# A change to a kernel

A Trainium2 kernel in raw Bass. Each change is traced through the code before it is run; then its result is given, and at the end why.

## The inputs

From the reference program:

~~~python
D_MODEL = 1024
BATCH = 1
SEQ = 512
DEPTH = 2
GRID_W = 64
CTX_LEN = 256
HEAD_DIM = 64
N_HEADS_A = 8
N_KV_A = 2
N_HEADS_B = 8
N_KV_B = 2
BRANCH_WIDTH = 512
CONV_K = 3
WINDOW = 128
Q_BLOCK = 128
N_BRANCH = 3
N_EXPERTS = 16
EXPERT_HIDDEN = 1024
CAPACITY_FACTOR = 2
ROPE_BASE = 10000.0
EPS = 1e-6
NEG_INF = -1e30
KV_A = N_KV_A * HEAD_DIM
KV_B = N_KV_B * HEAD_DIM
KV_END = 2 * KV_A + 2 * KV_B
OFF_QA = KV_END
OFF_QB = OFF_QA + N_HEADS_A * HEAD_DIM
OFF_CONV = OFF_QB + N_HEADS_B * HEAD_DIM
OFF_GATE = OFF_CONV + 3 * BRANCH_WIDTH
PROJ_WIDTH = OFF_GATE + N_BRANCH * D_MODEL
DEPTH_2 = 1
A_HEAD_DIM = 64
A_HEADS_PER_GROUP = 4
A_GROUPS = ((128, 1), (512, 4), (2048, 16))
A_HEADS = A_HEADS_PER_GROUP * len(A_GROUPS)
A_WIDTH = A_HEADS * A_HEAD_DIM
A_OUT = A_HEADS_PER_GROUP * A_HEAD_DIM
A_ROT_DIM = A_HEAD_DIM // 4
A_ROPE_THETA = 500000.0
B_HEADS = 8
B_NOPE = 64
B_ROPE = 32
B_QK = B_NOPE + B_ROPE
B_V = 64
B_Q_RANK = 512
B_KV_RANK = 256
B_ROPE_THETA = 10000.0
def setup_inputs(seed=0):
    out = dict(first_inputs(seed))
    for name, value in second_inputs(seed + 1).items():
        if name != "x":
            out[name + "_2"] = value
    return out
def setup_inputs(seed=0):
    import zlib
    import numpy as np
    out = dict(_drawn_inputs(seed))
    spreads = {}
    factors = {'g_mix': 3.532,
     'g_ffn': 4.627,
     'qg_a': 8.0,
     'kg_a': 8.0,
     'qg_b': 8.0,
     'kg_b': 8.0,
     'sink_b': 8.0,
     'b_gate_2': 64.0,
     'mla_q_norm_2': 22.68,
     'norm_mix_pre_2': 6.072,
     'mla_kv_norm_2': 8.0,
     'w_o_a_2': 3.127,
     'norm_mix_post_2': 8.0,
     'norm_mlp_pre_2': 8.0,
     'norm_mlp_post_2': 21.702}
    for name, (base, spread) in spreads.items():
        noise = np.random.default_rng([zlib.crc32(name.encode()), seed]).standard_normal(out[name].shape)
        drawn = base * np.exp(spread * noise) if base else spread * noise
        out[name] = __import__('jax').numpy.asarray(drawn.astype(out[name].dtype))
    for name, factor in factors.items():
        out[name] = (out[name] * factor).astype(out[name].dtype)
    return out
~~~

## The kernel

This version passes the check below. Parts that the changes do not touch are left out, as marked.

~~~python
from contextlib import ExitStack
import numpy as np
import concourse.bass as bass
from concourse import mybir
F32 = mybir.dt.float32
BF16 = mybir.dt.bfloat16
F32R = mybir.dt.float32r
U32 = mybir.dt.uint32
ALU = mybir.AluOpType
ACT = mybir.ActivationFunctionType
AX = mybir.AxisListType.X
D = 1024
# ... lines 13 to 15 left out
KD = 8
# ... lines 17 to 58 left out
    at, off = {}, 0
    for n, a in parts.items():
        at[n] = (off, a.shape[1])
# ... lines 62 to 71 left out
    def up(self, stage, *name):
        self.n += 1
        assert self.settled or (stage, name) not in self.value
        self.value[stage, name] = self.n
        return self.sem, 1
    def at(self, stage, *name):
        return self.sem, self.value[stage, name] if self.settled else 1
class Banks:
    def __init__(self, tiles):
        self.tiles, self.of, self.held = tiles, {}, {}
# ... lines 82 to 84 left out
    def take(self, key, *freed):
        tile, when = self.queue.pop(0)
        self.queue.append((tile, freed))
        self.of[key] = tile
        return tile, when
    def in_order(self):
        at = {id(tile): n for n, tile in enumerate(self.tiles)}
        self.queue.sort(key=lambda x: at[id(x[0])])
    def hold(self, key, *freed):
        tile, when = self.queue.pop(0)
        self.held[key] = (tile, freed)
        self.of[key] = tile
# ... lines 97 to 100 left out
    def then_inc(self, sem, by):
        return self
    def wait_ge(self, sem, value):
        return self
    def matmul(self, *a, **k):
        return self
# ... lines 107 to 112 left out
    def wait_ge(self, sem, value):
        if self.counts.get(id(sem), 0) < value:
            self.counts[id(sem)] = value
            self.e.wait_ge(sem, value)
# ... lines 117 to 132 left out
        self.tensor_copy, self.tensor_reduce, self.reciprocal = e.tensor_copy, e.tensor_reduce, e.reciprocal
        self.max, self.match_replace, self.memset, self.stream_shuffle = e.max, e.match_replace, e.memset, e.stream_shuffle
        self.max_index, self.transpose = e.max_index, e.transpose
class Weights:
    def __init__(self, key, slots):
        self.key, self.slots = key, slots
        self.pieces, self.units, self.n, self.unit, self.plain, self.heads = [], [], 0, {}, {}, set()
    def split(self, name, cols, *pieces):
        first, size = self.n, 0
        for srcs, many in pieces:
# ... lines 143 to 145 left out
        self.unit[name] = len(self.units)
# ... lines 147 to 152 left out
class Slots:
    def __init__(self, aps, sems, once=0, first=None):
        self.aps, self.sems, self.count, self.n, self.turn = aps, sems, [0] * len(sems), 0, len(aps) - once
        self.first = first or range(len(aps))
# ... lines 157 to 175 left out
def build(nc, I, cst, cmask, crope, at, out):
    ctx = ExitStack()
    with ctx:
        def sb(name, cols, dt=F32):
            return ctx.enter_context(nc.sbuf_tensor(name, [128, cols], dt))
        def sem(name):
            return ctx.enter_context(nc.semaphore(name))
        arena_at = -(-nc.sbuf_base // 32) * 32
        arena = sb("arena", 4 * 6144)
        AR = lambda a, n: arena[:, a:a + n]
        XT = AR(0, 6144).rearrange("p (k t) -> p k t", k=KD)
        R1, R2 = 12288, 18432
        tmp_at = -(-nc.sbuf_base // 32) * 32
        tmp = sb("tmp", 5632)
        C = sb("consts", cst.shape[1])
        K = lambda n: C[:, at[n][0]:at[n][0] + at[n][1]]
        MB = sb("maskb", NMASK, BF16)
        ones = sb("ones", 128)
        PT = sb("PT", 256)
        mod = sb("mod", 2 * 96)
# ... lines 196 to 198 left out
        eps = sb("eps", 1)
        wr = sb("wr", 256)
        sm = sb("sm", 64)
        aff = sb("aff", 192)
        ring = sb("ring", KEPT * SLOT)
        rows = tmp[:, 4864:5120]
        whole = ctx.enter_context(nc.psum_tensor("ps", [128, 4096], F32))
        bank = Banks([whole[:, 1024 * i:1024 * i + 1024] for i in range(4)])
# ... lines 207 to 209 left out
        s_c, s_m, s_x, s_r, s_out, s_rows, s_sk, s_cr = (
            sem(n) for n in ("s_c", "s_m", "s_x", "s_r", "s_out", "s_rows", "s_sk", "s_cr"))
# ... lines 212 to 215 left out
        s_hs = sem("s_hs")
# ... lines 217 to 225 left out
        p_pt, p_xt, p_mod, p_modt, dn, p_bo, p_n, a_hd, a_sc, a_tr, a_pv, p_br, p_rt, p_xs, e_in, e_tr, e_dn, e_cb, p_out = signals(
            "p_pt", "p_xt", "p_mod", "p_modt", "dn", "p_bo", "p_n", "a_hd", "a_sc", "a_tr", "a_pv", "p_br", "p_rt", "p_xs",
            "e_in", "e_tr", "e_dn", "e_cb", "p_out")
        c_st, c_mod, hi, c_xh, c_ev, c_sq, c_ln, c_ex, n_sq, n_ln, n_rs, a_ex, a_pt, a_rb, g_sg, r_act, c_xs, e_si, e_y, c_out = signals(
            "c_st", "c_mod", "hi", "c_xh", "c_ev", "c_sq", "c_ln", "c_ex", "n_sq", "n_ln", "n_rs", "a_ex", "a_pt", "a_rb", "g_sg",
            "r_act", "c_xs", "e_si", "e_y", "c_out")
        d_st, d_mod, d_md, lo, d_y, d_xl, d_sw, d_z, d_s, d_o, d_cv, a_rm, a_ng, a_su, a_rc, a_tl, a_ov, d_wg, d_xo, r_dve, e_hb, e_ht, e_st, d_lz, d_ff, d_an, d_out = signals(
            "d_st", "d_mod", "d_md", "lo", "d_y", "d_xl", "d_sw", "d_z", "d_s", "d_o", "d_cv", "a_rm", "a_ng", "a_su", "a_rc", "a_tl", "a_ov",
            "d_wg", "d_xo", "r_dve", "e_hb", "e_ht", "e_st", "d_lz", "d_ff", "d_an", "d_out")
        l_rc, l_na, l_ma, l_an = signals("l_rc", "l_na", "l_ma", "l_an")
# ... lines 236 to 245 left out
        def select_memory(l):
# ... lines 247 to 251 left out
            m.rows = m.stack.enter_context(nc.sbuf_tensor(f"rows{l}", [128, 1024 * n], F32))[:, :].rearrange("p (c d) -> p c d", c=n)
            return m
        def expert_memory(l):
            m = Mem()
            m.stack = ctx.enter_context(ExitStack())
            if l:
                m.hbuf = AR(10240, 2048)
                m.stack.enter_context(nc.sbuf_tensor("early1", [128, EARLY[1] * SLOT], F32))
# ... lines 260 to 264 left out
            m.stack.enter_context(nc.sbuf_tensor("apart", [128, 512], F32))
# ... lines 266 to 273 left out
        with nc.sbuf_tensor("ada", [128, 12288], F32) as ada:
# ... lines 275 to 291 left out
        QUERIES, MERGED1, RING1, EARLY1, CONVOLVED, HALF_MERGED, VALUES, STRIPS = (0, 1), 2, (3, 4, 5), range(6, 12), (12, 13), 14, 15, 16
        identb = MB[:, MI:MI + 128]
        ident = K("ident")
# ... lines 295 to 297 left out
        modv = mod[:, :].rearrange("p (l j w) -> p l j w", l=2, w=2)
        A1v = A1[:, :].rearrange("p (l m k w) -> p l m k w", l=2, m=2, w=2)
        MR0 = TR = tmp[:, 3840:4352]
        ACC = [tmp[:, 4352 + 512 * i:4864 + 512 * i] for i in (0, 1)]
        RS = tmp[:, 5376:5632].rearrange("p (s q w b) -> p s q w b", s=2, q=4, w=2)
# ... lines 303 to 305 left out
        sqr = [tmp[:, i * 768:(i + 1) * 768] for i in range(2)]
        rst = tmp[:, 1536:2304]
        raw2 = [tmp[:, 2304 + i * 768:3072 + i * 768] for i in range(2)]
        work = [tmp[:, i * 768:(i + 1) * 768] for i in range(5)]
        stat = [sm[:, 8 * i:8 * i + 8] for i in range(8)]
        xload = AR(R1, 6144).rearrange("p (c d) -> p c d", c=6)
        QO = AR(6144, 6144).rearrange("p (c t) -> p c t", c=8)
        MG = AR(R1, 6144).rearrange("p (c t) -> p c t", c=8)
        OC = AR(R2, 3072).rearrange("p (c t) -> p c t", c=4)
        KT = AR(R2 + 3072, 1536).rearrange("p (c t) -> p c t", c=2)
        VT = AR(R2 + 4608, 1536).rearrange("p (c d) -> p c d", c=6)
        XS0 = AR(R1, 3072).rearrange("p (b k c) -> p b k c", b=4, k=8)
        XS1 = AR(R1, 4096).rearrange("p (b k c) -> p b k c", b=4, k=8)
# ... lines 319 to 322 left out
        qol, ocl, brh = (nc.alloc_sbuf_tensor_at(n, [128, c], F32R, offset=arena_at + 4 * o)[:, :].rearrange("p (c t) -> p c t", t=T0)
                         for n, o, c in (("qol", 6144, 6144), ("ocl", R2, 3072), ("brh", R2 + 3072, 3072)))
        GX = gx[:, :].rearrange("p (g t) -> p g t", g=8)
        YX = [[[y[:, 1024 * j:1024 * j + 1024] for j in (0, 1)] for y in ys] for ys in ((y0, y1), (y2, y3))]
        LISTS = [[AR(R2 + 768 * i, 768) for i in range(4)], [AR(10240 + 512 * i, 512) for i in range(4)]]
        affT = aff[:, 0:96].rearrange("p (t e) -> p t e", t=6)
        TAKE, PICK = aff[:, 96:112].bitcast(U32), aff[:, 112:144]
# ... lines 330 to 335 stand in the diff
               **{(0, k): ADA_L[:, 1024 * (k - 3):1024 * (k - 3) + 1024] for k in range(3, 8)},
               **{(1, k): AR(6144 + 1024 * k, 1024) for k in range(6)},
               **{(1, k): ADA_H[:, 3072 + 1024 * (k - 6):3072 + 1024 * (k - 6) + 1024] for k in (6, 7)}}
        ORDER = {0: [(0, k) for k in range(5)], 1: [(0, k) for k in range(5, 8)] + [(1, k) for k in range(6)], 2: [(1, 6), (1, 7)]}
        PARTS = ((0,), (1,))
        def ada_columns(h, k):
# ... lines 342 to 350 left out
        def spread(groups, slots):
            tasks = iter([(g, c) for g in groups for c in range(5)])
            return {slot: [x for _, x in zip(range(many), tasks)] for slot, many in slots}
# ... lines 354 to 454 left out
        for i, of in enumerate(ES[1].sems):
# ... lines 456 to 463 left out
        def halves_of(X, u):
            first, last, cols, size = X.units[u]
# ... lines 466 to 468 left out
        def split_pieces(X, u):
            first, last = X.units[u][:2]
# ... lines 471 to 480 left out
        def act_high(e, X, u, only=None):
# ... lines 482 to 484 left out
            for q, (s, srcs, many, kind, what, arrived) in split_pieces(X, u)[slice(None) if only is None else slice(only, only + 1)]:
# ... lines 486 to 489 left out
                e.activation(in_heads(X, u, m.WH[:, o:o + many]), heads_of(X, u, halves.aps[s], many), ACT.Copy).then_inc(*hi.up(X.key, q))
        def dve_low(e, X, u, only=None):
# ... lines 492 to 499 left out
        def sp_dense(e, X, before, between={}):
# ... lines 501 to 509 left out
        def pe_linear3(e, X, name, M, T, key, *freed, low=None):
# ... lines 511 to 523 left out
            i.then_inc(*dn.up(X.key, u))
        def pe_values3(e, X, name, chunks, low, key, *freed, behind=None):
# ... lines 526 to 534 left out
            first = X.units[u][0]
            for k in range(KD):
                if k % 4 == 0:
                    e.wait_ge(*lo.at(X.key, first + k // 4))
# ... lines 539 to 544 left out
                if k == 3:
                    i.then_inc(*dn.up(X.key, u, "half"))
                if behind and k < KD - 1:
                    behind(k)
            i.then_inc(*dn.up(X.key, u))
        def aside(t, c):
            return t[:, 2 * c:2 * c + 2, 512:768]
        def act_aside(e, X, what, src, c):
            m = MD[int(X.key[1])]
            e.activation(aside(m.XH, c), src[:, c, 0:NX].rearrange("p (h t) -> p h t", h=2), ACT.Copy).then_inc(*c_xh.up(X.key, what, c))
# ... lines 555 to 559 left out
        def pe_aside(e, X, name, what, M, kn, o, last, key, *freed):
# ... lines 561 to 572 left out
            if last:
                i.then_inc(*dn.up(X.key, u))
            else:
                i.then_inc(*p_br.up(X.key, "aside", name, o))
        def pe_mod(e, part, ks):
# ... lines 578 to 589 left out
            if ks[-1] == KD - 1:
                i.then_inc(*p_mod.up("mod", part))
        def act_mod(e, part):
            e.wait_ge(*p_mod.at("mod", part))
            for h in PARTS[part]:
                e.activation(MR0[:, 256 * h:256 * h + 256], bank.of["mod"][:, 512 * h:512 * h + 256], ACT.Copy).then_inc(*c_mod.up("mod", h))
        def pe_modt(e, part):
            ps = bank.of["mod"]
            for h in PARTS[part]:
                e.wait_ge(*c_mod.at("mod", h))
# ... lines 600 to 602 left out
                i.then_inc(*p_modt.up("mod", 0, h))
            if part == len(PARTS) - 1:
                bank.back("mod")
        def dve_mod(e, part):
            for h in PARTS[part]:
                e.wait_ge(*p_modt.at("mod", 0, h))
# ... lines 609 to 618 left out
        def dve_gain(e, pair, many=2):
# ... lines 620 to 635 left out
                        e.tensor_scalar(ACC[w], src, csv[:, 0, w:w + 1], None, ALU.mult).then_inc(*d_md.up("mod", g, k, w))
# ... lines 637 to 651 left out
        def pe_fold(e, pair):
# ... lines 653 to 658 left out
            sums = RS[:, pair % 2, :, 0:many].rearrange("p q w (k g) -> p g q w k", g=4)
# ... lines 660 to 670 left out
            e.tensor_tensor(o, ps, b.unsqueeze(3).broadcast_to([128, 4, 4, many]), ALU.add).then_inc(*d_mod.up("mod", pair, 1))
            if n2 != 1:
                dve_gain(e, pair, many)
        def act_square(e, stage, k, src, T, bufs, total=None, seen=lambda t: t):
# ... lines 675 to 696 left out
        def act_square_tail(e, stage, k, many, src, T, bufs, total, seen=lambda t: t):
# ... lines 698 to 724 left out
        def pe_total(e, stage, kn, T, total, last):
            pe_norm_take(e, stage)
            ps = bank.of["norm", stage]
            e.wait_ge(*l_na.at(stage, kn - 2))
            for a, b in segs(T):
                e.matmul(ps[:, a:b], ones[:, :], total[:, a:b], start=True, stop=False)
            e.wait_ge(*n_sq.at(stage, kn - 1))
            for a, b in segs(T):
                i = e.matmul(ps[:, a:b], ones[:, :], last[:, a:b], start=False, stop=True)
            i.then_inc(*p_n.up(stage, kn - 1))
        def act_rstd(e, stage, kn, T, n):
            r = rst[:, 0:T]
            e.wait_ge(*p_n.at(stage, kn - 1))
            e.activation(r, bank.of["norm", stage][:, 0:T], ACT.Ln, bias=eps[:, 0:1], scale=1.0 / n).then_inc(*n_ln.up(stage))
            e.wait_ge(*n_ln.at(stage))
            e.activation(r, r, ACT.Exp, scale=-0.5).then_inc(*n_rs.up(stage))
# ... lines 741 to 797 left out
            e.tensor_copy(PT[:, 0:128], bank.of["bias"][:, 0:128]).then_inc(*d_st.up("st", "bias"))
# ... lines 799 to 814 left out
                e.tensor_copy(PT[:, 128:256], bank.of["rows"][:, 0:128]).then_inc(*d_st.up("st", "PT"))
        def dve_masks(e):
            e.wait_ge(s_sink, 16)
            e.tensor_scalar(less[:, :], sink[:, :], -1.0, None, ALU.mult).then_inc(*d_st.up("st", "less"))
            e.wait_ge(s_m, 16)
            e.tensor_copy(MB[:, :], AR(R2, NMASK)).then_inc(*d_st.up("st", "mask"))
# ... lines 821 to 865 left out
        def act_split_mod(e, l, k):
            m, X = MD[l], WX[l]
            for w, (a, b) in enumerate(segs(T0)):
                e.wait_ge(*d_y.at(X.key, k, w))
                e.activation(m.XH[:, k, a:b], raw2[k % 2][:, a:b], ACT.Identity,
                             bias=mcol(l, 0, k, w)).then_inc(*c_xh.up(X.key, "mod", k, w))
# ... lines 872 to 919 left out
        def dve_rope(e, stage, n, T, M, sin, dst, lo_, normed, swap=SWAP16):
# ... lines 921 to 1069 left out
        def dve_soft(e, A, i):
# ... lines 1071 to 1077 left out
            if s["sink"] is None:
                e.tensor_scalar(ng, mx, -s["scale"], None, ALU.mult).then_inc(*a_ng.up(A.stage, i))
            else:
                f = lambda t: t if s["U"] == 2 else t.rearrange("p (g b) -> p g b", g=2)
                less, sk = s["sink"]
                e.scalar_tensor_tensor(out=f(ng), in0=f(mx), scalar=-s["scale"], in1=less, op0=ALU.mult, op1=ALU.min).then_inc(*a_ng.up(A.stage, i))
                e.wait_ge(*a_ng.at(A.stage, i))
                e.tensor_tensor(f(A.small(i, 3)), f(ng), sk, ALU.add).then_inc(*a_ng.up(A.stage, i, "sink"))
        def act_soft(e, A, i):
# ... lines 1087 to 1094 left out
            if s["sink"] is not None:
                e.wait_ge(*a_ng.at(A.stage, i, "sink"))
                e.activation(A.small(i, 3), A.small(i, 3), ACT.Exp).then_inc(*a_ex.up(A.stage, i, "sink"))
        def dve_sums(e, A, i):
# ... lines 1099 to 1103 left out
            e.reciprocal(A.small(i, 0), A.small(i, 2)).then_inc(*a_rc.up(A.stage, i))
# ... lines 1105 to 1117 left out
        def act_turn(e, A, i):
# ... lines 1119 to 1123 left out
            e.activation(dst, src, ACT.Copy).then_inc(*a_pt.up(A.stage, i))
# ... lines 1125 to 1134 left out
        def pe_product(e, A, g):
            pv = A.groups[g]["pv"]
            first = A.ends[g - 1] + 1 if g else 0
# ... lines 1138 to 1153 left out
        def act_product(e, A, g):
# ... lines 1155 to 1157 left out
            e.activation(whole_product, turned.of[A.stage, "o", g], ACT.Copy).then_inc(*a_rb.up(A.stage, g))
# ... lines 1159 to 1293 left out
        def act_branch0(e, br, c):
            e.activation(brh[:, c, :], branch_source(br)[:, c, :], ACT.Copy).then_inc(*c_xh.up("x0", br, c))
# ... lines 1296 to 1299 left out
        def pe_branch0(e, br, d, dd, freed):
# ... lines 1301 to 1313 left out
            if dd:
                i.then_inc(*dn.up("x0", u))
            else:
                i.then_inc(*p_br.up("x0", "aside", ("b", br, d), 0))
        def branched(l, br, d):
            if d % 2:
                return dn.at(f"x{l}", WX[l].unit["b", br, d])
            return p_br.at(f"x{l}", "aside", ("b", br, d + 1), 0)
        def pe_merge(e, l):
# ... lines 1323 to 1334 left out
                                continue
                            pe_aside(e, X, ("b", br, d), br, 128, 4, 128 * dd, dd, (X.key, "b", br, d - 1 + dd),
                                     d_wg.at(X.key, t - 1 + dd))
            for d in range(KD):
                pe_linear3(e, X, ("o", d), 128, T, (X.key, "o", d), d_xo.at(X.key, d), low=(lambda k: d_xl.at(X.key, "out", k)) if d == 0 else None)
                if ("o", d) in FOLDS[l]:
# ... lines 1341 to 1347 stand in the diff
            if 0 in blocks:
                ps, when = bank.hold((f"e{l}", "lgp"), r_dve.at(f"e{l}", "lgp"))
                for w in when:
                    e.wait_ge(*w)
                e.wait_ge(*r_dve.at(f"e{l}", "wr"))
            ps = bank.of[f"e{l}", "lgp"]
            e.wait_ge(*d_xo.at(WX[l].key, blocks[-1]))
            for k in blocks:
                for w, (a, b) in enumerate(segs(T)):
                    o = 128 * w + 16 * k
                    i = e.matmul(ps[32 * (k % 4):32 * (k % 4) + 32, a:b], RW[:, o:o + 32], XT[:, k, a:b],
                                 start=k < 4, stop=k > 3, skip_group_check=True)
            if 7 in blocks:
                i.then_inc(*p_rt.up(f"e{l}", "lgp"))
                bank.back((f"e{l}", "lgp"))
        def act_merge(e, l):
            X = WX[l]
            T = T0 if l == 0 else NX
            for br in range(3):
                if br:
                    e.wait_ge(*dn.at(X.key, X.unit["b", br - 1, 7]))
# ... lines 1369 to 1373 left out
                for d in range(KD):
                    t = 8 * br + d
                    act_high(e, X, X.unit["g", br, d] + 1)
                    e.wait_ge(*dn.at(X.key, X.unit["g", br, d]))
# ... lines 1378 to 1382 left out
            e.wait_ge(*dn.at(X.key, X.unit["g", 2, 7]))
            for d in range(KD):
                e.wait_ge(*(l_ma.at(X.key, 16 + d)))
                e.activation(MD[l].XH[:, d, 0:T], MG[:, d, 0:T], ACT.Copy).then_inc(*c_xh.up(X.key, "out", d))
            for d in range(KD):
                act_high(e, X, X.unit["o", d] + 1)
                if d:
                    e.wait_ge(*d_xo.at(X.key, d - 1))
# ... lines 1391 to 1397 stand in the diff
            def weigh(br, d):
                t = 8 * br + d
                g = work[t % 5][:, 0:T]
                e.wait_ge(*g_sg.at(X.key, t))
                e.wait_ge(*branched(l, br, d))
# ... lines 1403 to 1431 left out
            e.wait_ge(s_r, 32)
            e.wait_ge(*dn.at(X.key, X.unit["b", 2, 7]))
            e.memset(RW[:, 128 * many:128 * many + 16], 0.0).then_inc(*r_dve.up(f"e{l}", "wr0"))
            e.wait_ge(*d_mod.at("mod", 3 * l + 2, "A"))
            for w in range(many):
                e.tensor_tensor(RW[:, 128 * w:128 * w + 128].rearrange("p (k e) -> p k e", e=16), wrv[:, l],
                                A1v[:, l, 1, :, w:w + 1].broadcast_to([128, 8, 16]), ALU.mult).then_inc(
                                    *r_dve.up(f"e{l}", *(("wr",) if w == many - 1 else ("wr", w))))
            for d in range(KD):
                dve_low(e, X, X.unit["o", d] + 1)
                e.wait_ge(*dn.at(X.key, X.unit["o", d]))
                for w, (a, b) in enumerate(segs(T)):
                    e.scalar_tensor_tensor(out=XT[:, d, a:b], in0=bank.of[X.key, "o", d][:, a:b], scalar=mcol(l, 2, d, w), in1=XT[:, d, a:b],
                                           op0=ALU.mult, op1=ALU.add).then_inc(*d_xo.up(X.key, *((d,) if b == T else (d, "x"))))
                for task in TASKS[l].get(("o", d), []):
# ... lines 1447 to 1452 stand in the diff
            for br in (1, 2):
                for d in range(KD):
                    t = 8 * br + d
                    e.wait_ge(*d_wg.at(X.key, t))
                    if br == 2:
                        e.wait_ge(*l_ma.at(X.key, t - 8))
                    e.tensor_tensor(MG[:, d, 0:T], MG[:, d, 0:T], work[t % 5][:, 0:T], ALU.add).then_inc(*l_ma.up(X.key, t))
            for k in range(1, KD - 1):
                pool_square(e, f"f{l}", k, T, sqr, tmp[:, 2304:3072])
        def choice(l):
            ntc = 6 - 2 * l
            sides = [(0, 512, 64, 0, 4)] + ([] if l else [(512, 768, 32, 4, 6)])
            return f"e{l}", T0 if l == 0 else NX, ntc, sides
        def pe_choice(e, l):
            st, T, ntc, sides = choice(l)
            L_, (BEST, FOUND, INDEX) = LISTS[l], FOUNDS[l]
            m = ME[l]
            def rows(c):
                ps, when = bank.take((st, "h2", c), r_act.at(st, "h2", c))
                for w in when:
                    e.wait_ge(*w)
# ... lines 1474 to 1504 stand in the diff
            e.wait_ge(*r_dve.at(st, "mu"))
            for a, b, cap, c0, c1 in sides:
                r = 8 * c0
                for j in range((c1 - c0) // 2):
# ... lines 1509 to 1516 stand in the diff
            e.wait_ge(*r_dve.at(st, "index"))
            if l == 0:
                e.matmul(ps[0:64, 0:16], INDEX[0:16, :], ident[0:16, 0:16], start=True, stop=True, skip_group_check=True)
            for n, of in enumerate((INDEX, BEST)):
                for j in (0, 1):
                    i = e.matmul(ps[64 * j:64 * j + 64, 16 + 8 * n:24 + 8 * n], of[0:16, :], ident[0:16, j:16:2],
                                 start=n == 0 and (l == 1 or j == 1), stop=True, skip_group_check=True)
            if l == 0:
                e.matmul(ps[64:96, 512:528], INDEX[32:48, 0:32], ident[32:48, 32:48], start=True, stop=True, skip_group_check=True)
                for n, of in enumerate((INDEX, BEST)):
                    for h in (0, 1):
                        for x in (0, 1):
                            r = 64 * h + 32 * x
                            i = e.matmul(ps[r:r + 32, 528 + 8 * n:536 + 8 * n], of[32:48, 0:32], ident[32:48, 32 + x:48:2],
                                         start=n == 0 and r != 64, stop=True, skip_group_check=True)
            i.then_inc(*p_rt.up(st, "ix"))
# ... lines 1533 to 1540 left out
        def pe_rows(e, l, n, half=0):
# ... lines 1542 to 1553 left out
            for j in range(4 if l else 8):
                if l:
                    i = e.transpose(tile[:, 128 * j:128 * j + 128], block_of(1, MO[1].taken[:, n % 4], 4 * half + j), ident)
                else:
                    i = e.transpose(tile[:, 128 * j:128 * j + 96], block_of(0, MO[0].taken[0:96, n % 2], j), ident[0:96, 0:96])
            i.then_inc(*p_xs.up(st, n, half))
        def act_rows(e, l, n, half=0):
# ... lines 1561 to 1567 left out
            for k in range(4 * half, 4 * half + 4) if l else range(KD):
                if l:
                    e.activation(XS1[:, n % 4, k], tile[:, 128 * (k % 4):128 * (k % 4) + 128], ACT.Identity, bias=RS1[:, 8 + k:9 + k],
                                 scale=RS1[:, k:k + 1]).then_inc(*c_xs.up(st, n, k))
                    continue
                for w, (a, b) in enumerate(((0, 64), (64, 96))):
                    e.activation(XS0[:, n % 4, k, a:b], tile[:, 128 * k + a:128 * k + b], ACT.Identity, bias=mcol(0, 3, k, w),
                                 scale=A1v[:, 0, 1, k, w:w + 1]).then_inc(*c_xs.up(st, n, *((k,) if w else (k, "x"))))
        def act_choice(e, l):
            st, T, ntc, sides = choice(l)
            m = ME[l]
# ... lines 1579 to 1590 stand in the diff
                e.wait_ge(*r_act.at(st, "h2", c))
                e.dma_start(h2d[l][128 * c:128 * c + 128, :], ME[l].rows[:, c]).then_inc(s_hs, 16)
        def dve_choice(e, l):
            st, T, ntc, sides = choice(l)
# ... lines 1595 to 1616 stand in the diff
                e.tensor_tensor(af[:, 4:6], lg[:, 4:6], wide_st[:, 4:6], ALU.subtract).then_inc(*r_dve.up(st, "af"))
                e.memset(L_[3][32:64, 0:192], 0.0).then_inc(*r_dve.up(st, "lists"))
            e.wait_ge(*r_dve.at(st, "af"))
            e.wait_ge(*r_act.at(st, "ex"))
            e.tensor_reduce(s1, af, AX, ALU.add).then_inc(*r_dve.up(st, "su"))
            e.wait_ge(*r_dve.at(st, "su"))
            e.reciprocal(s1, s1).then_inc(*r_dve.up(st, "over"))
            e.wait_ge(*r_dve.at(st, "over"))
            e.tensor_tensor(af, af, wide_st, ALU.mult).then_inc(*r_dve.up(st, "mu"))
            E, W0, W1, _ = L_
# ... lines 1627 to 1629 left out
            e.wait_ge(*p_rt.at(st, "E"))
            for a, b, cap, c0, c1 in sides:
                r = 8 * c0
                e.tensor_copy(E[r:r + 32, 0:(b - a) // 2], bank.of[st, "E"][r:r + 32, 0:(b - a) // 2]).then_inc(
                    *r_dve.up(st, *(("E",) if c1 == ntc else ("E", "x"))))
# ... lines 1635 to 1652 left out
            e.stream_shuffle(other[0:p, :], L_[3][0:p, 0:128], [(i + 16) % 32 for i in range(32)]).then_inc(*r_dve.up(st, "other"))
            e.wait_ge(*r_dve.at(st, "other"))
            for a, b, cap, c0, c1 in reversed(sides):
                name = () if c0 == 0 else ("c",)
                rows = slice(8 * c0, 8 * c0 + 16)
# ... lines 1658 to 1668 left out
            e.wait_ge(*p_rt.at(st, "ix"))
            ps = bank.of[st, "ix"]
            if l == 0:
                e.tensor_copy(TAKE[0:64, :], ps[0:64, 0:16]).then_inc(*r_dve.up(st, "take", "x"))
                e.tensor_scalar(TAKE[64:96, :], ps[64:96, 512:528], float(NX), None, ALU.add).then_inc(*r_dve.up(st, "take"))
                e.tensor_copy(PICK[:, 16:32], ps[:, 528:544]).then_inc(*r_dve.up(st, "pick", "c"))
            else:
                e.tensor_copy(TAKE[:, 0:8], ps[:, 16:24]).then_inc(*r_dve.up(st, "take"))
# ... lines 1677 to 1716 left out
        def dve_gates(e, l):
# ... lines 1718 to 1725 left out
            e.wait_ge(s_hs, 96)
# ... lines 1727 to 1799 left out
        def act_turned(e):
            for k in range(KD):
                e.wait_ge(*d_xo.at("e1", 0, k))
                e.activation(XT[:, k, 0:512], TURN[k % 2], ACT.Copy).then_inc(*c_xs.up("e1", "turned", k))
# ... lines 1804 to 1925 left out
        def act_outer(e, l, p):
# ... lines 1927 to 1930 left out
            if l == 0:
                for h in (0, 1):
                    r = ctx_rows(p, h)
                    e.activation(YC[p // 2 % 2][0][r, 512 * h:512 * h + 512], pc[r, :], ACT.Copy,
                                 scale=PICK[r, 24 + p:25 + p]).then_inc(*e_y.up(st, p, "c", h))
# ... lines 1936 to 2049 left out
        gain, ssq, scale, over = tmp[:, 4096:5120], sm[:, 0:6], sm[:, 8:12], sm[:, 24:28]
# ... lines 2051 to 2112 left out
        def pe_second(e):
# ... lines 2114 to 2192 left out
            def down(f, c, ns):
                wh, wl = halves_of(X2, X2.unit["f2", f])
                ps = bank.of["acc", c]
                for p, (h, w) in enumerate(((x2.XH, wh), (x2.XH, wl), (x2.XL, wh))):
                    for n in ns:
                        i = e.matmul(ps[:, n:n + 512], ff_part(h, f)[c], w[:, 0, n:n + 512], start=f == 0 and p == 0, stop=f == 31 and p == 2,
                                     skip_group_check=True)
# ... lines 2200 to 2228 left out
        def act_second(e):
# ... lines 2230 to 2271 left out
            for hp in range(4):
# ... lines 2273 to 2275 left out
                e.activation(KH[64:96, hp, :], KP[64:96, 0, :], ACT.Copy).then_inc(*c_ev.up("x2", "kp", hp))
            for c in range(4):
                e.wait_ge(*(p_br.at("x2", "vh", c) if c < 3 else p_br.at("x2", "ukv")))
                e.activation(VH[:, c, :], bank.of["x2", "vh", c][:, 0:512], ACT.Copy).then_inc(*c_ev.up("x2", "vh", c))
                e.activation(KH[64:96, 4 + c, :], KP[64:96, 0, :], ACT.Copy).then_inc(*c_ev.up("x2", "kp", 4 + c))
# ... lines 2281 to 2283 left out
            for br in (0, 1):
                if br:
                    e.wait_ge(*dn.at("x2", X2.unit["b", 0, 7]))
# ... lines 2287 to 2289 left out
                for d in range(KD):
                    t = 8 * br + d
                    act_high(e, X2, X2.unit["g", br, d] + 1)
                    e.wait_ge(*dn.at("x2", X2.unit["g", br, d]))
                    if t > 4:
                        e.wait_ge(*(d_wg.at("x2", t - 5) if t < 13 else l_ma.at("x2", t - 5)))
                    e.activation(work[t % 5][:, 0:NX], bank.of["x2", "g", t][:, 0:NX], ACT.Sigmoid, bias=colB(48 + t)).then_inc(*g_sg.up("x2", t))
                    if d % n == n - 1:
                        act_high(e, X2, X2.unit["b", br, d] + 1)
            e.wait_ge(*dn.at("x2", X2.unit["g", 1, 7]))
            for d in range(KD):
                e.wait_ge(*l_ma.at("x2", 8 + d))
                e.activation(x2.XH[:, d, 0:NX], MX[:, d, :], ACT.Copy).then_inc(*c_xh.up("out", d))
# ... lines 2303 to 2314 left out
            e.dma_start(gain, I["norm_mlp_post_2"].rearrange("(o n) -> o n", o=1).broadcast_to([128, D])).then_inc(s_sk, 16)
            act_split_gain(e, "ffgain")
            def ahead(f):
                e.wait_ge(*d_ff.at("ff", f))
                if f > 9:
                    e.wait_ge(*dn.at("x2", X2.unit["f2", f - 8]))
                elif f > 1:
                    e.wait_ge(*dn.at("x2", X2.unit["f1", 31]))
                e.activation(ff_tile(x2.XH, f), halved(FF[:, f, :], f), ACT.Copy).then_inc(*c_xh.up("ff", f))
            for f in range(32):
                act_high(e, X2, X2.unit["f1", f] + 1)
                e.wait_ge(*dn.at("x2", X2.unit["f1", f]))
# ... lines 2327 to 2329 left out
                if f == 0:
                    e.wait_ge(*p_out.at("back", 3))
                    e.activation(BACK[3], quarters(bank.of["back", 3]), ACT.Copy).then_inc(*c_out.up("fin", "back", 3))
# ... lines 2333 to 2338 left out
            e.activation(sm[:, 16:17], eps[:, 0:1], ACT.Sqrt, bias=eps[:, 0:1]).then_inc(*n_ln.up("set"))
            for c in range(3):
                e.wait_ge(*p_out.at("acc", c))
                e.activation(SQ[c], quarters(bank.of["acc", c]), ACT.Square, accum_out=ssq[:, c:c + 1]).then_inc(*n_sq.up("ne", c))
                e.wait_ge(*n_sq.at("ne", c))
                e.activation(scale[:, c:c + 1], ssq[:, c:c + 1], ACT.Sqrt, bias=eps[:, 0:1], scale=1.0 / D).then_inc(*n_ln.up("ne", c))
            for n in (0, 512):
                e.wait_ge(*p_out.at("acc", 3, n))
                e.activation(SQ[3][:, n // 256:n // 256 + 2], quarters(bank.of["acc", 3])[:, n // 256:n // 256 + 2], ACT.Square,
                             accum_out=ssq[:, 3 + n // 512:4 + n // 512]).then_inc(*n_sq.up("ne", 3, n))
                if n == 0:
                    e.wait_ge(*n_sq.at("ne", 3, 0))
                    e.activation(ssq[:, 5:6], ssq[:, 3:4], ACT.Identity, bias=eps[:, 0:1], scale=1.0 / D).then_inc(*n_ln.up("ne", 3, 0))
            e.wait_ge(*n_ln.at("ne", 3, 0))
            e.wait_ge(*n_sq.at("ne", 3, 512))
            e.activation(scale[:, 3:4], ssq[:, 4:5], ACT.Sqrt, bias=ssq[:, 5:6], scale=1.0 / D).then_inc(*n_ln.up("ne", 3))
        def dve_norm(e, stage, dst, kn, base):
            e.wait_ge(*n_rs.at(stage))
# ... lines 2357 to 2359 left out
        def dve_add_normed(e, sig, stage, src, base):
# ... lines 2361 to 2363 left out
            e.wait_ge(*n_rs.at(stage[0]))
# ... lines 2365 to 2373 left out
        def dve_second(e):
# ... lines 2375 to 2377 left out
            e.wait_ge(*n_rs.at("n2"))
# ... lines 2379 to 2405 left out
            for br in (0, 1):
# ... lines 2407 to 2409 left out
                for d in range(KD):
# ... lines 2411 to 2416 left out
                    for dd in range(d - n + 1, d + 1):
# ... lines 2418 to 2420 left out
                        e.wait_ge(*(dn.at("x2", X2.unit["b", br, d]) if dd == d else p_br.at("x2", "aside", ("b", br, d), 128 * (dd - d + n - 1))))
# ... lines 2422 to 2424 left out
            for d in range(KD):
                dve_low(e, X2, X2.unit["o", d] + 1)
                e.wait_ge(*dn.at("x2", X2.unit["o", d]))
# ... lines 2428 to 2432 left out
            e.wait_ge(*n_rs.at("nf"))
# ... lines 2434 to 2451 left out
            def inverse(c):
                e.wait_ge(*n_ln.at("ne", c))
                e.reciprocal(over[:, c:c + 1], scale[:, c:c + 1]).then_inc(*d_out.up("fin", "over", c))
                e.wait_ge(*d_out.at("fin", "over", c))
            part = lambda t, n: t[:, n // 256:n // 256 + 2]
            def gained(c):
                e.wait_ge(*n_sq.at("ne", c))
                e.tensor_tensor(OUT[c], quarters(bank.of["acc", c]), quarters(gain), ALU.mult).then_inc(*d_out.up("fin", "y", c))
            def gained_half(n):
                e.wait_ge(*n_sq.at("ne", 3, n))
# ... lines 2462 to 2537 left out
        def sp_experts(e, l):
            X = WX[l]
            last = {}
            for p, x in enumerate(X.pieces):
# ... lines 2542 to 2545 left out
                e.wait_ge(*free_of(X, last[2 * s + 1]))
            if l:
                e.wait_ge(*d_xl.at("x1", "out", KD - 1))
                sp_expert(e, l, MERGED1)
                sp_expert(e, l, HALF_MERGED)
# ... lines 2551 to 2565 stand in the diff
                    sp_expert(e, l, n)
            user = {x[0]: x[4] for name, x in EL[l][:used]}
            for n in range(used, len(EL[l])):
                s, freed = EL[l][n][1][0], EL[l][n][1][4]
                e.wait_ge(*user[s][0].at(*user[s][1:]))
                sp_expert(e, l, n)
# ... lines 2572 to 2589 left out
        def sp_program(e):
            sp_start(e)
            def mods_first(e, s):
# ... lines 2593 to 2596 left out
                if s == 5:
                    e.dma_start(AR(R2, NMASK), cmask).then_inc(s_m, 16)
                    for l in (0, 1):
                        e.dma_start(wrv[:, l], I["w_router"][l].rearrange("(k p) e -> p k e", p=128)).then_inc(s_r, 16)
# ... lines 2601 to 2610 left out
            first = lambda X, name: next(p for p, x in enumerate(X.pieces) if x[3:5] == ("split", X.units[X.unit[name]][0]))
# ... lines 2612 to 2614 left out
            def ropes(e):
                e.wait_ge(*d_xo.at("e1", 7, KD - 1))
                e.dma_start(AR(Z, 2048), crope[:, 0:2048]).then_inc(s_cr, 16)
# ... lines 2618 to 2660 left out
    c, at, masks, rope = constants()
# ... lines 2662 to 2669 left out
~~~

## The check

Each version is built for the chip and then run in the instruction-level simulator with its race detector on. The run must end, and the outputs must be finite and agree with the reference within bounds. A version can fail by a data race, a semaphore race, a deadlock, NaN or inf, wrong values, a read of memory that it has not written, or a refusal by the build. The simulator fills memory that was never written with NaN and refuses most reads of bytes that still belong to an earlier tile.

## Change 1, to the kernel above

~~~diff
--- before.py
+++ after.py
@@ -330,6 +330,7 @@
         FOUNDS = [(t[3][0:64, 0:64], t[3][0:64, 128:192].bitcast(U32), t[3][0:64, 64:128]) for t in LISTS]
         wrv = wr[:, :].rearrange("p (l k e) -> p l k e", l=2, k=8)
         ROUTES = AR(R2 + 3072, 272), tmp[:, 4864:5008]
+        BIAS_ROW = AR(R2 + 3440, 16), tmp[:, 5072:5088]
         RC = sm[:, 40:46]
         RS1 = sm[:, 48:64]
         ADA = {**{(0, k): ADA_H[:, 1024 * k:1024 * k + 1024] for k in range(3)},
@@ -1341,7 +1342,17 @@
                     pe_fold(e, FOLDS[l]["o", d])
                 if d == 5:
                     pe_router(e, l, range(4))
-            pe_total(e, f"f{l}", KD, T, tmp[:, 2304:3072], sqr[0])
+                    pe_bias_row(e, l)
+        def pe_bias_row(e, l):
+            st, many = f"e{l}", 2 - l
+            ps, when = bank.take((st, "bias row"), r_dve.at(st, "bias row"))
+            for w in when:
+                e.wait_ge(*w)
+            e.wait_ge(s_r, 32)
+            e.wait_ge(*d_mod.at("mod", 3 * l + 1, 1))
+            for k in range(KD):
+                i = e.matmul(ps[0:many, 0:16], modv[:, l, 24 + k, 0:many], wrv[:, l, k], start=k == 0, stop=k == KD - 1)
+            i.then_inc(*p_rt.up(st, "bias row"))
         def pe_router(e, l, blocks):
             RW = ROUTES[l]
             T = T0 if l == 0 else NX
@@ -1391,7 +1402,9 @@
                     act_square(e, f"f{l}", d - 1, XT[:, d - 1, 0:T], T, sqr, tmp[:, 2304:3072])
             e.wait_ge(*d_xo.at(X.key, KD - 1))
             act_square(e, f"f{l}", KD - 1, XT[:, KD - 1, 0:T], T, sqr, tmp[:, 2304:3072])
-            act_rstd(e, f"f{l}", KD, T, D)
+            columns = RC[:, 0:T // 128]
+            e.wait_ge(*p_n.at(f"f{l}", KD - 1))
+            e.activation(columns, bank.of[f"e{l}", "lg"][:, 512:512 + T // 128], ACT.Sqrt, bias=eps[:, 0:1], scale=1.0 / D).then_inc(*n_ln.up(f"f{l}"))
         def dve_merge(e, l):
             X = WX[l]
             T = T0 if l == 0 else NX
@@ -1447,6 +1460,9 @@
                     dve_mod_part(e, X, *task)
                 if ("o", d - 1) in FOLDS[l]:
                     dve_fold(e, FOLDS[l]["o", d - 1])
+                if d == 6:
+                    e.wait_ge(*p_rt.at(f"e{l}", "bias row"))
+                    e.tensor_copy(BIAS_ROW[l][0:many], bank.of[f"e{l}", "bias row"][0:many, 0:16]).then_inc(*r_dve.up(f"e{l}", "bias row"))
         def pool_merge(e, l):
             X = WX[l]
             T = T0 if l == 0 else NX
@@ -1474,31 +1490,30 @@
                 for k in range(KD):
                     i = e.transpose(ps[:, k * 128:(k + 1) * 128], XT[:, k, c * 128:(c + 1) * 128], ident)
                 i.then_inc(*p_rt.up(st, "h2", c))
-            pe_router(e, l, range(4, KD))
-            rows(0)
-            lg, when = bank.take((st, "lg"), r_dve.at(st, "af"))
+            lg, when = bank.take((st, "lg"), r_dve.at(st, "logits"))
             for w in when:
                 e.wait_ge(*w)
-            for k in range(KD):
-                for a, b, cap, c0, c1 in sides:
-                    e.matmul(lg[:, 16 * c0:16 * c1].rearrange("p (c e) -> p c e", e=16), modv[:, l, 24 + k, c0 // 4:c0 // 4 + 1].broadcast_to([128, 128]),
-                             wrv[:, l, k].unsqueeze(1).broadcast_to([128, c1 - c0, 16]), start=k == 0 and c0 == 0, stop=False,
-                             skip_group_check=True)
-            e.wait_ge(*n_rs.at(f"f{l}"))
-            for c in range(ntc):
-                i = e.matmul(lg[:, 512 + c:513 + c], rst[:, 128 * c:128 * c + 128], ident[:, 0:1], start=c == 0, stop=True, skip_group_check=True)
-            for n, of in enumerate((A1v[:, 1, 1, :, 0], modv[:, 1, 24:32, 0]) if l else ()):
-                for j in (0, 1):
-                    for h in (0, 1):
-                        o = 520 + 8 * n + j
-                        i = e.matmul(lg[64 * h:64 * h + 64, o:o + 7:2], ident[:, j:128:2], of[:, h:8:2], start=False, stop=True,
-                                     skip_group_check=True)
-            i.then_inc(*p_rt.up(st, "rc"))
+            def sums(src, first):
+                for c in range(ntc):
+                    i = e.matmul(lg[:, 512 + c:513 + c], src[:, 128 * c:128 * c + 128], ones[:, 0:1], start=first and c == 0, stop=not first,
+                                 skip_group_check=True)
+                return i
+            e.wait_ge(*l_na.at(f"f{l}", KD - 2))
+            sums(tmp[:, 2304:3072], True)
+            pe_router(e, l, range(4, KD))
+            e.wait_ge(*n_sq.at(f"f{l}", KD - 1))
+            sums(sqr[0], False).then_inc(*p_n.up(f"f{l}", KD - 1))
+            e.wait_ge(*r_dve.at(st, "bias row"))
+            for w, (a, b, cap, c0, c1) in enumerate(sides):
+                e.matmul(lg[:, 128 + 16 * c0:128 + 16 * c1].rearrange("p (c e) -> p c e", e=16), ident[0:2 - l, w:w + 1].broadcast_to([2 - l, 128]),
+                         BIAS_ROW[l][0:2 - l].unsqueeze(1).broadcast_to([2 - l, c1 - c0, 16]), start=w == 0, stop=True, skip_group_check=True)
             e.wait_ge(*r_dve.at(st, "lgp"))
             for c in range(ntc):
                 i = e.matmul(lg[:, 16 * c:16 * c + 16], L_[1][:, 128 * c:128 * c + 128], K("fold")[:, 0:16], start=False, stop=True, skip_group_check=True)
             i.then_inc(*p_rt.up(st, "lg"))
+            rows(0)
             rows(1)
+            rows(2)
             ps, when = bank.take((st, "E"), r_dve.at(st, "E"))
             for w in when:
                 e.wait_ge(*w)
@@ -1509,8 +1524,19 @@
                     o = 16 * c0 + 32 * j
                     i = e.matmul(ps[r:r + 32, 128 * j:128 * j + 128], aff[:, o:o + 32], ident, start=j == 0, stop=True, skip_group_check=True)
             i.then_inc(*p_rt.up(st, "E"))
-            for c in range(2, ntc):
+            for c in range(3, ntc):
                 rows(c)
+            if l:
+                ps, when = bank.take((st, "rows"), r_act.at(st, "rows"))
+                for w in when:
+                    e.wait_ge(*w)
+                for n, of in enumerate((A1v[:, 1, 1, :, 0], modv[:, 1, 24:32, 0])):
+                    for j in (0, 1):
+                        for h in (0, 1):
+                            o = 8 * n + j
+                            i = e.matmul(ps[64 * h:64 * h + 64, o:o + 7:2], ident[:, j:128:2], of[:, h:8:2], start=n == 0 and j == 0, stop=True,
+                                         skip_group_check=True)
+                i.then_inc(*p_rt.up(st, "rows"))
             ps, when = bank.take((st, "ix"), r_dve.at(st, "pick"))
             for w in when:
                 e.wait_ge(*w)
@@ -1579,12 +1605,16 @@
             def rows(c):
                 e.wait_ge(*p_rt.at(st, "h2", c))
                 e.activation(m.rows[:, c], bank.of[st, "h2", c][:, :], ACT.Copy, scale=RC[:, c:c + 1]).then_inc(*r_act.up(st, "h2", c))
+            e.activation(sm[:, 16:17], eps[:, 0:1], ACT.Exp).then_inc(*r_act.up(st, "set"))
             e.wait_ge(*r_dve.at(st, "rc"))
             rows(0)
             e.wait_ge(*r_dve.at(st, "af"))
             e.activation(aff[:, 0:16 * ntc], aff[:, 0:16 * ntc], ACT.Exp).then_inc(*r_act.up(st, "ex"))
             for c in range(1, ntc):
                 rows(c)
+            if l:
+                e.wait_ge(*p_rt.at(st, "rows"))
+                e.activation(RS1, bank.of[st, "rows"][:, 0:16], ACT.Copy).then_inc(*r_act.up(st, "rows"))
         def pool_choice(e, l):
             st, T, ntc, sides = choice(l)
             for c in range(ntc):
@@ -1595,22 +1625,26 @@
             L_, (BEST, FOUND, INDEX) = LISTS[l], FOUNDS[l]
             m = ME[l]
             n = 16 * ntc
-            e.wait_ge(*n_rs.at(f"f{l}"))
             e.wait_ge(*p_rt.at(st, "lgp"))
-            e.tensor_tensor(L_[1][:, 0:T], bank.of[st, "lgp"][:, 0:T], rst[:, 0:T], ALU.mult).then_inc(*r_dve.up(st, "lgp"))
-            e.wait_ge(*p_rt.at(st, "rc"))
-            e.tensor_copy(RC[:, 0:ntc], bank.of[st, "lg"][:, 512:512 + ntc]).then_inc(*r_dve.up(st, "rc"))
-            if l:
-                e.tensor_copy(RS1, bank.of[st, "lg"][:, 520:536]).then_inc(*r_dve.up(st, "rows"))
+            e.tensor_copy(L_[1][:, 0:T], bank.of[st, "lgp"][:, 0:T]).then_inc(*r_dve.up(st, "lgp"))
             s1 = sm[:, 32:32 + ntc]
-            lg = bank.of[st, "lg"][:, 0:n].rearrange("p (t e) -> p t e", e=16)
+            logits = L_[0][:, 256:256 + n]
+            lg = logits.rearrange("p (t e) -> p t e", e=16)
             af = affT[:, 0:ntc, :]
             wide_st = s1.unsqueeze(2).broadcast_to([128, ntc, 16])
+            e.wait_ge(*n_ln.at(f"f{l}"))
+            e.reciprocal(RC[:, 0:ntc], RC[:, 0:ntc]).then_inc(*r_dve.up(st, "rc"))
+            e.wait_ge(*r_dve.at(st, "rc"))
             e.wait_ge(*p_rt.at(st, "lg"))
+            e.tensor_tensor(lg, bank.of[st, "lg"][:, 0:n].rearrange("p (t e) -> p t e", e=16),
+                            RC[:, 0:ntc].unsqueeze(2).broadcast_to([128, ntc, 16]), ALU.mult).then_inc(*r_dve.up(st, "scaled"))
+            e.wait_ge(*r_dve.at(st, "scaled"))
+            e.tensor_tensor(logits, logits, bank.of[st, "lg"][:, 128:128 + n], ALU.add).then_inc(*r_dve.up(st, "logits"))
+            e.wait_ge(*r_dve.at(st, "logits"))
             e.tensor_reduce(s1, lg, AX, ALU.max).then_inc(*r_dve.up(st, "mx"))
             e.wait_ge(*r_dve.at(st, "mx"))
             paired = lambda t, how: t.rearrange(f"p ({how} e) -> p a b e", a=2, b=2)
-            e.tensor_tensor(paired(aff[:, 0:64], "b a"), paired(bank.of[st, "lg"][:, 0:64], "a b"),
+            e.tensor_tensor(paired(aff[:, 0:64], "b a"), paired(logits[:, 0:64], "a b"),
                             s1[:, 0:4].rearrange("p (a b) -> p a b", a=2).unsqueeze(3).broadcast_to([128, 2, 2, 16]),
                             ALU.subtract).then_inc(*r_dve.up(st, *(("af",) if l else ("af", "x"))))
             if l == 0:
@@ -2551,15 +2585,17 @@
                 for s in range(KEPT):
                     ring(s)
                     sp_expert(e, l, RING1[s])
-                e.wait_ge(*p_n.at(f"f{l}", KD - 1))
-                for n in EARLY1:
+                e.wait_ge(*dn.at(X.key, X.unit["o", KD - 1]))
+                for n, row in zip(EARLY1, (None, None, None, 1, 2, 3)):
+                    if row:
+                        e.wait_ge(*r_act.at(f"e{l}", "h2", row))
                     sp_expert(e, l, n)
             else:
                 for n in range(used):
                     if n < KEPT:
                         ring(n)
                     elif n < KEPT + EARLY[l]:
-                        e.wait_ge(*p_n.at(f"f{l}", KD - 1))
+                        e.wait_ge(*dn.at(X.key, X.unit["o", KD - 1]))
                     else:
                         e.wait_ge(*p_rt.at(f"e{l}", "ix"))
                         e.wait_ge(s_g[1], 16)
~~~

### Trace

1. Hunks in order.
   - `BIAS_ROW` is added: arena columns R2+3440..3456 for l=0, tmp 5072..5088 for l=1.
   - `pe_total` is dropped. `pe_bias_row` is added at d == 5, with one bank take, semaphore p_rt "bias row" and output ps[0:many, 0:16].
   - ACT: Ln/Exp into `rst` becomes a Sqrt from lg[:, 512:] into RC, signalled on n_ln.
   - DVE: a bias copy at d == 6.
   - PE choice: sums go into lg[:, 512+c], bias into lg[:, 128+], fold into lg[:, 0:]. Three `rows` come before E. A new bank "rows" is taken for l=1.
   - ACT choice: a dummy Exp to sm[:, 16], and RS1 is now written by ACT.
   - DVE choice: raw lgp copy, reciprocal of RC, and logits in L_[0][:, 256:256+n].
   - SP: the p_n waits become dn("o", 7), with h2 waits between some loads.

2. Does BIAS_ROW collide? For l=0, RW is R2+3072..3344 and BIAS_ROW starts at R2+3440. Both lie in `brh`, whose PE readers end at unit ("b", 2, 7), and DVE waits for that before its RW memset. LISTS[0] ends at R2+3072. For l=1, RW is tmp 4864..5008 and the row starts at 5072. It overlaps ACC[1] (4864..5376), but DVE has already waited for `d_mod.at("mod", 3 * l + 2, "A")`, the last gain of that layer. No conflict shows in the printed lines.

3. Bias matmul: the stationary operand is modv[:, l, 24+k, 0:many], [128, 2] or [128, 1], and the moving one is [128, 16]. Output is 2 or 1 rows, start at k=0 and stop at k=7. Columns 24..31 are the second half of pair 3l+1, whose signal ("mod", pair, 1) is printed in the fold and is waited for. `s_r` >= 32 covers wrv. DVE copies exactly the written rows [0:many, 0:16].

4. Could the extra bank deadlock the merge? lgp is held and bias takes one. The o6 and o7 takes wait for earlier d_xo, for the d_mod of a fold at d == 5, or at worst for r_dve "bias row". DVE raises that after o6 and such a fold, needing p_rt "bias row" and the fold's p_modt, which PE issued before o6. No cycle.

5. The lg tile is 1024 columns, two 2 KiB banks.
   - First `sums`: c=0 has start, clearing bits of the upper bank, and c=1..5 overwrite. The second `sums` adds sqr[0]. Neither has another start in that bank.
   - Lower bank: bias w=0 has start; w=1 writes disjoint columns (192..224) and overwrites. Fold, with start=False, meets clear bits at 0..96 and overwrites.
   
   By the Trainium skill's PSUM page this is the wanted result, since the clear touches only its own 2 KiB bank. ACT's Sqrt reads the upper bank while PE writes the lower, so there is no bank collision.

6. Operands: ident[0:2, w:w+1] broadcast to [2, 128] selects row w, so every token gets BIAS_ROW[w]. For l=1 it is K=1. Each DVE op has at most one PSUM input. The arithmetic is fold(lgp) · 1/sqrt(ss/D+eps) + bias, which equals the former value because the scale is per token.

7. RC: ACT writes 6 or 4 columns and raises n_ln. DVE waits n_ln, takes the reciprocal, raises "rc" and waits for it itself. ACT `rows` waits "rc". lg is freed by "logits", after DVE's last read, and ACT's read precedes n_ln. Logits in L_[0] 256..352 lie beside E's 0..256. The "scaled" and "logits" waits are present.

8. Choice banks by hand, FIFO over four tiles, l=1: lg, h2 0, h2 1, h2 2, E, h2 3, "rows", ix. Row 2 may reuse lg's bank, which needs "logits"; the lg matmuls stand before it on PE. E needs "mu", which needs "ex", which needs "af"; ACT reaches Exp after only rows(0). "rows" waits for h2 from an earlier row, and ACT drains those. No deadlock.

9. SP: dn("o", 7) shows PE has finished its operands. Previously p_n also implied d_xo 7. Whether early slots alias something DVE still reads in its "o", 6 tasks is in omitted lines. The h2 waits are satisfied by ACT without those weights, as far as printed.

10. RS1 for l=1. Formerly DVE wrote it and raised r_dve "rows" before "af", and ACT waited for "af" before any later use. That wait closed the cross-engine read. Now ACT's last choice instruction is `e.activation(RS1, bank.of[st, "rows"][:, 0:16], ACT.Copy).then_inc(*r_act.up(st, "rows"))`. The reader is ACT too: `bias=RS1[:, 8 + k:9 + k], scale=RS1[:, k:k + 1]` in `act_rows`. Who waits for r_act "rows"? The diff adds only one such wait, the freed condition in `bank.take((st, "rows"), r_act.at(st, "rows"))`, and the omitted lines are unchanged, so none can name this new signal directly.

11. Does the bank condition close it by a chain through PE? The last four takes are E, h2 3, "rows", ix, on four distinct banks. A next take would get E's bank, a second h2 3's, and only a third would wait for r_act "rows". Whether `pe_rows(e, 1, 0)` raises p_xs without it depends on how it comes by its bank and what PE waits for first, which omitted lines decide. The gather chain does not help: the stores wait for r_act "h2", whose last value, h2 3, is below "rows". The ix matmuls wait for "index" from DVE.

12. Does ACT's queue order close it? The Trainium skill's VectorE page reports that a ScalarE accumulator output used as the next op's `scale` is read stale without a semaphore. Issue order is not completion. The kernel itself puts a wait between such pairs, as in `e.wait_ge(*n_ln.at(stage))` between Ln and Exp.

13. The dummy Exp to sm[:, 16:17] reads eps only, and no printed reader of sm column 16 exists nearby. Fine.

14. Weighing: numbers, banks and deadlock checks close. The open place is RS1 in layer 1, written and read on ACT with no wait of its own. Next is the looser SP wait, which cannot be settled. The forecast is a data race on RS1, with reserve because the bank order in the omitted lines might supply the edge.

Verdict before the run: it fails with a data race (chance of passing: 42 in 100).

### Result

The version passed the check. It also gave the right result on a Trainium2 chip.

## Why change 1 passed

A near version failed with a semaphore race:

~~~text
SemaphoreRace: SP (I-25810) waits for semaphore $136 s_hs >= 112, which can be met by Pool (I-24764) (incremented it to 112) and also by Pool (I-24768) (incremented it to 144): on hardware the wait may pass after either.
~~~

From that version to this one:

~~~diff
--- before.py
+++ after.py
@@ -2587,7 +2587,7 @@
                     sp_expert(e, l, RING1[s])
                 e.wait_ge(*dn.at(X.key, X.unit["o", KD - 1]))
-                for n, stored in zip(EARLY1, (0, 16, 48)):
-                    if stored:
-                        e.wait_ge(s_hs, 96 + stored)
+                for n, row in zip(EARLY1, (None, None, None, 1, 2, 3)):
+                    if row:
+                        e.wait_ge(*r_act.at(f"e{l}", "h2", row))
                     sp_expert(e, l, n)
             else:
~~~

The place that breaks in the near version is SP's pacing of the layer-1 early loads. That version waited on `s_hs`, which every store in `pool_choice` raises by 16 through `.then_inc(s_hs, 16)`. Six layer-0 stores bring it to 96, so 112 and 144 were meant as the first and third layer-1 stores. The message says `s_hs >= 112` can be met by I-24764 or by I-24768. Several stores can be in flight on one semaphore, and the Trainium skill's DMA page says such a count does not tell which of them has landed. The rule therefore stands in both the message and a skill page.

The passing version waits with `e.wait_ge(*r_act.at(f"e{l}", "h2", row))` for rows 1, 2 and 3. Each value belongs to one ACT instruction, and ACT is a strict FIFO engine. The printed ACT rows need PE, DVE and a bank, none of these loads, so no cycle appears. The first three loads wait only for `dn` of ("o", 7). What the row waits protect is not printed; likely they only pace the DMAs.

The arithmetic holds as well: the token scale commutes with the fold, and the bias is added after scaling.

The trace in hindsight. The forecast of a race on RS1 in step 14 was wrong, and steps 11 and 12 led to it. Step 10 is right that no unchanged line can name the new r_act "rows" directly. Step 11 then follows only the bank, store and index chains. But `at` returns one counter and a value (`return self.sem, self.value[stage, name]`), and `take` leaves it in the bank queue as the freed condition of "rows", so a PE wait for the conditions left in the queue would cover the RS1 write too. The printed lines showed no missing edge, only an unseen one. The exact edge for RS1 is likely among unprinted lines; the passing run names none.

Step 12 stretches a measurement of a ScalarE accumulator output to a plain activation output. It is a fair warning and no proof of a race.

Step 9 passed over the change's real danger in a sentence: whether the new SP waits name one increment each. `r_act.at(f"e{l}", "h2", row)` against the shared `.then_inc(s_hs, 16)` shows that they do.

Step 8 speaks of four tiles and does not mention the one held for "lgp", which returns after the lg take. That hold is why row 2 gets lg's bank, as the step says, and the last four takes in step 11 still stand.

To carry over. When a load's start is tied to progress in a stream of DMA stores, check that the wait names a signal only one instruction can bring to that value, or takes the total of all the increments in flight on it; a partial count on a semaphore shared by in-flight DMAs does neither.
